# A change to a kernel

A Trainium2 kernel in Tile. Each change is traced through the code before it is run; then its result is given, and at the end why.

## The inputs

From the reference program:

~~~python
D_MODEL = 1024
BATCH = 1
SEQ = 1024
DEPTH = 2
GRID_W = 64
CTX_LEN = 256
N_EVEN = (DEPTH + 1) // 2
N_ODD = DEPTH // 2
D_FF = -(-8 * D_MODEL // (3 * 256)) * 256
RMS_EPS = 1e-6
FOURIER_CH = D_MODEL // 2
FOURIER_GROUPS = 4
FOURIER_GDIM = FOURIER_CH // FOURIER_GROUPS
HY_CH = D_MODEL - FOURIER_CH
HY_ORDER = 2
HY_SHORT = 3
HY_BANDS = 16
HY_EMB = 1 + 2 * HY_BANDS
HY_FILTER_HID = 64
HY_FAST_DECAY = 0.3
HY_SLOW_DECAY = 1.5
HY_DECAY_TARGET = 1e-2
AB_IN = FOURIER_CH + (HY_ORDER + 1) * HY_CH
NA_HEADS = 16
NA_HEAD_DIM = D_MODEL // NA_HEADS
NA_KH_MAX = 8
NA_KW = 16
NA_QCOLS = NA_KW
NA_KCOLS = 2 * NA_KW
kernel_name = "hybrid_fnet_hyena_natten_dit"
_drawn_inputs = setup_inputs
def setup_inputs(seed: int = 0) -> dict:
    key = jax.random.key(seed)
    ks = jax.random.split(key, 26)
    D = D_MODEL
    def nrm(k, shape, s):
        return jax.random.normal(k, shape, jnp.float32) * s
    return {
        "x": nrm(ks[0], (BATCH, SEQ, D), 1.0),
        "c": nrm(ks[1], (BATCH, D), 1.0),
        "ctx": nrm(ks[2], (BATCH, CTX_LEN, D), 1.0),
        "c_ctx": nrm(ks[3], (D,), 1.0),
        "ada_w": nrm(ks[4], (DEPTH, D, 6 * D), 0.5 * D ** -0.5),
        "ada_b": nrm(ks[5], (DEPTH, 6 * D), 0.02),
        "norm1_g": 1.0 + nrm(ks[6], (DEPTH, D), 0.02),
        "norm2_g": 1.0 + nrm(ks[7], (DEPTH, D), 0.02),
        "ffn_w_gate": nrm(ks[8], (DEPTH, D, D_FF), D ** -0.5),
        "ffn_w_up": nrm(ks[9], (DEPTH, D, D_FF), D ** -0.5),
        "ffn_w_down": nrm(ks[10], (DEPTH, D_FF, D), D_FF ** -0.5),
        "ab_w_in": nrm(ks[11], (N_EVEN, D, AB_IN), D ** -0.5),
        "ab_w_out": nrm(ks[12], (N_EVEN, FOURIER_CH + HY_CH, D), D ** -0.5),
        "hy_conv_w": nrm(ks[13], (N_EVEN, HY_SHORT, (HY_ORDER + 1) * HY_CH), HY_SHORT ** -0.5),
        "hy_conv_b": nrm(ks[14], (N_EVEN, (HY_ORDER + 1) * HY_CH), 0.02),
        "hy_f_w1": nrm(ks[15], (N_EVEN, HY_EMB, HY_FILTER_HID), HY_EMB ** -0.5),
        "hy_f_b1": nrm(ks[16], (N_EVEN, HY_FILTER_HID), 0.02),
        "hy_f_freq": 1.0 + nrm(ks[17], (N_EVEN, HY_FILTER_HID), 0.02),
        "hy_f_w2": nrm(ks[18], (N_EVEN, HY_FILTER_HID, HY_FILTER_HID), HY_FILTER_HID ** -0.5),
        "hy_f_b2": nrm(ks[19], (N_EVEN, HY_FILTER_HID), 0.02),
        "hy_f_w3": nrm(ks[20], (N_EVEN, HY_FILTER_HID, 2 * HY_ORDER * HY_CH), HY_FILTER_HID ** -0.5),
        "hy_bias": nrm(ks[21], (N_EVEN, HY_ORDER, HY_CH), 0.5),
        "na_w_qkv": nrm(ks[22], (N_ODD, D, 3 * D), D ** -0.5),
        "na_w_out": nrm(ks[23], (N_ODD, D, D), D ** -0.5),
        "na_rpb": nrm(ks[24], (N_ODD, NA_HEADS, 2 * NA_KH_MAX - 1, 2 * NA_KW - 1), 0.1),
        "final_g": 1.0 + nrm(ks[25], (D,), 0.02),
    }
def setup_inputs(seed=0):
    import zlib
    import numpy as np
    out = dict(_drawn_inputs(seed))
    spreads = {}
    factors = {'norm1_g': 8.0,
     'norm2_g': 6.653,
     'hy_conv_b': 8.0,
     'hy_f_w1': 3.333,
     'hy_f_b1': 8.0,
     'hy_f_freq': 8.0,
     'hy_f_w2': 2.947,
     'hy_f_b2': 8.0,
     'hy_f_w3': 3.165,
     'na_rpb': 8.0,
     'final_g': 2.813}
    for name, (base, spread) in spreads.items():
        noise = np.random.default_rng([zlib.crc32(name.encode()), seed]).standard_normal(out[name].shape)
        drawn = base * np.exp(spread * noise) if base else spread * noise
        out[name] = __import__('jax').numpy.asarray(drawn.astype(out[name].dtype))
    for name, factor in factors.items():
        out[name] = (out[name] * factor).astype(out[name].dtype)
    return out
~~~

## The kernel

This version passes the check below. Parts that the changes do not touch are left out, as marked.

~~~python
import math
from contextlib import ExitStack, nullcontext
import numpy as np
import concourse.bass as bass
import concourse.tile as tile
from concourse import mybir
from concourse.masks import make_identity
F32 = mybir.dt.float32
F32R = mybir.dt.float32r
F16 = mybir.dt.float16
BF16 = mybir.dt.bfloat16
AF = mybir.ActivationFunctionType
ALU = mybir.AluOpType
AX = mybir.AxisListType.X
MUL, ADD, SUB, MAX, MIN = ALU.mult, ALU.add, ALU.subtract, ALU.max, ALU.min
P = 128
D = 1024
KB = D // P
LAT = 1024
# ... lines 20 to 22 left out
NEG = -1.0e30
# ... lines 24 to 26 left out
OFF = {0: 0, 1: 512, 3: 512, 4: 768}
KSTART = (0, 8, 24, 32)
# ... lines 29 to 47 left out
def _blk(m):
    kk, n = m.shape
    return m.reshape(kk // P, P, n).transpose(1, 0, 2)
def hyena_consts(L):
    f = np.float32
    H = L // 2
# ... lines 54 to 92 left out
        for j, part in enumerate(_parts16(m)):
# ... lines 94 to 97 left out
def fourier_consts(L):
    H = L // 2
# ... lines 100 to 116 left out
    _, c, s, _ = fourier_consts(LAT)
    fc = np.zeros((2, 4, 2, P, 512), np.float32)
    for i, m in enumerate((c, s)):
        for j, part in enumerate(_hilo(m)):
            fc[i, :, j] = part.reshape(4, P, 512)
    out["fc_l"] = fc
    _, c, s, _ = fourier_consts(CTX)
# ... lines 124 to 162 left out
class Builder:
# ... lines 164 to 188 left out
    def S4(self, dt=F32, w=1024):
        return self.p4.tile([P, w], dt, tag="s4", name=self.nm("s4"))
    def S2(self, dt=F32, w=512):
        return self.p2.tile([P, w], dt, tag="s2", name=self.nm("s2"))
    def G(self, dt=F32, w=512):
        return self.pg.tile([P, w], dt, tag="g", name=self.nm("g"))
# ... lines 195 to 201 left out
    def PS(self):
        self.pk = (self.pk + 1) % self.banks
        return self.PQ() if self.pk >= 6 else self.pp.tile([P, 512], F32, tag="ps", name=self.nm("ps"))
    def PP(self):
        return self.pp.tile([P, 512], F32, tag="ps", name=self.nm("ps"))
# ... lines 207 to 216 left out
    def ldr(self, out, in_):
        self.last_ldr = self.nc.gpsimd.dma_start(out, in_).ins
    def tap(self, name, ap):
        if self.taps is not None and name in self.taps:
# ... lines 221 to 223 left out
    def mm(self, o, l, r, st, sp):
        self.nc.tensor.matmul(o, l, r, start=st, stop=sp)
    def split(self, src, hi, lo, pool=False):
        nc = self.nc
        self.last_hi = nc.scalar.copy(hi, src).ins
        eng = nc.gpsimd if pool else nc.vector
        self.last_lo = eng.tensor_tensor(lo, src, hi.bitcast(F32), SUB).ins
# ... lines 231 to 268 left out
        acc = {pc: self.PS() for pc in pcs}
# ... lines 270 to 279 left out
        for pc in (0, 1):
# ... lines 281 to 333 left out
        ps = self.PP()
# ... lines 335 to 408 left out
        if pc not in self.sq:
# ... lines 410 to 413 left out
    def rms_begin(self, pc, accs=None, c0=0):
# ... lines 415 to 417 left out
        ps = self.PS() if self.banks == 8 else self.PQ()
# ... lines 419 to 427 left out
    def rms_end(self, pc, c, copy=True):
# ... lines 429 to 433 left out
        ps = self.PS() if self.banks == 8 else self.PQ()
# ... lines 435 to 462 left out
        for pc, r in zip(pcs, self.rms(pcs)):
# ... lines 464 to 494 left out
        for sq, c0, cw in (("l", 0, 512), ("c", 512, 128)):
# ... lines 496 to 545 left out
    def filter_sum(self, sq, o, raw):
        nc = self.nc
        nb = 4 if sq == "l" else 1
        if sq == "l":
            acc = self.S4()
            for b in range(nb):
                t, x = acc if b == 0 else self.S4(), self.S4()
# ... lines 553 to 567 left out
        ps = self.PS()
# ... lines 569 to 577 left out
    def filter_spectrum(self, sq, o, raw):
# ... lines 579 to 587 left out
        nc.scalar.copy(fh[0][0:1, :], re[0:1, :])
        nc.vector.tensor_tensor(fh[1][0:1, :], re[0:1, :], fh[0][0:1, :].bitcast(F32), SUB)
        m0, m1 = self.mask[:, 0:1], self.mask[:, 1:2]
        fpi = self.PS()
        alt, one = self.alt[:, 2:4], self.alt[0:1, 0:2]
        fr0 = self.S2()
        def operands():
            for i in range(4):
                for b in range(nb):
# ... lines 597 to 607 left out
                    self.split(t, xh, xl)
                    yield xh, xl, self.cmat(2 * nb * P, a["ff_" + sq][i, b])
            yield None
        ops = operands()
        nxt = next(ops)
        for i in (0, 1, 2, 3):
            cls, eo = i % 2, i // 2
            accs = [self.PS() for _ in range(nb)]
            for b in range(nb):
# ... lines 617 to 621 left out
                nxt = next(ops)
# ... lines 623 to 636 left out
            for fb in range(nb):
# ... lines 638 to 641 left out
                nc.scalar.copy(t, accs[fb])
# ... lines 643 to 647 left out
        for _ in tot:
            pass
    def short_conv(self, acc, hb, inv):
# ... lines 651 to 656 left out
        for pc in (0, 1, 2):
# ... lines 658 to 660 left out
            nc.scalar.activation(t[:, :w], acc[pc][:, :w], AF.Identity, scale=w1, bias=bb)
# ... lines 662 to 666 left out
    def in_proj(self, u, fill):
# ... lines 668 to 676 left out
        sums, cols = self.sums_of, self.wcol
        staged, scales, ready = {}, {}, {}
        def stage(k):
            if k < 16:
                staged[k] = self.S4()
# ... lines 682 to 698 left out
        for k, nb in enumerate(order):
# ... lines 700 to 708 left out
            if nb < 4:
                self.p01 = [self.S2(), self.S2()]
                for pc in PCS:
                    t = self.S2(F32, 256) if pc == 2 else self.p01[pc]
                    w = WID[pc]
                    nc.scalar.mul(t[:, :w], acc[pc][:, :w], inv)
# ... lines 715 to 727 left out
            else:
                cb = hb - 8
                t = self.S4()
# ... lines 731 to 737 left out
    def hy_forward(self, sq, o):
        nc, a = self.nc, self.a
        PS, T = (self.PS, self.T) if sq == "l" else (self.PQ, self.T)
        nb = 4 if sq == "l" else 1
        H = nb * P
        ab = self.ab[sq]
        tr = {}
        for b in range(nb):
            for s in (0, 1):
                ps = PS()
# ... lines 748 to 751 left out
                self.split(ps, hi, lo)
# ... lines 753 to 755 left out
        for cls in (0, 1):
            for fb in range(nb):
                spec = []
                for i, s in ((cls, cls), (2 + cls, 1 - cls)):
                    mt = self.cmat(2 * H, a["vf_" + sq][i, fb], None, False)
                    mh, ml = mt[:, :H], mt[:, H:]
                    ps = PS()
                    for b in range(nb):
                        sl = slice(b * P, (b + 1) * P)
# ... lines 765 to 768 left out
                    spec.append(ps)
# ... lines 770 to 778 left out
                for kind, (x0, x1, op) in enumerate((((c, fr), (s, g), SUB), ((c, g), (s, fr2), ADD))):
# ... lines 780 to 783 left out
                    if nb == 4:
                        key = (kind, cls, fb // 2)
                        if key not in Y:
                            Y[key] = (self.S4(F32R), self.S4(F32R))
# ... lines 788 to 791 left out
                    self.split(t0, hi, lo)
                yield
    def hy_inverse(self, sq, o, y):
        nc, a = self.nc, self.a
        PS, T = (self.PS, self.T) if sq == "l" else (self.PQ, self.T)
        nb = 4 if sq == "l" else 1
        H = nb * P
# ... lines 799 to 802 left out
        for h in range(H // hw):
            if sq == "l":
                acc = [PS() for _ in range(4)]
            else:
                acc = [t[:, j:j + 256] for t in (PS(), PS()) for j in (0, 256)]
            mats = [(part, fi, i, fb) for part, fams in ((0, (0, 3)), (1, (1, 2))) for fi, i in enumerate(fams)
                    for fb in range(0, nb, 2)]
            ms = {}
            def product(part, fi, i, fb, cb):
                kind, cls = (0, i) if i < 2 else (1, i - 2)
                cs = slice(cb * P, (cb + 1) * P)
                for f in range(fb, min(fb + 2, nb)):
                    m = ms[(i, fb)][:, (f % 2) * 512:(f % 2) * 512 + 512]
                    if nb == 4:
                        yh, yl = (q[:, (f % 2) * 512:(f % 2) * 512 + 512][:, cs] for q in Y[(kind, cls, f // 2)])
                        first, last = fi == 0 and f == 0, fi == 1 and f == nb - 1
                        sl = slice(part * 256, part * 256 + 256)
                    else:
                        yh, yl = (q[:, cs] for q in Y[(kind, cls, 0)])
                        first, last = fi == 0 and part == 0, fi == 1 and part == 1
                        sl = slice(0, 256)
                    self.mm(acc[cb][:, sl], yh, m[:, 0:256], first, False)
                    self.mm(acc[cb][:, sl], yh, m[:, 256:512], False, False)
                    self.mm(acc[cb][:, sl], yl, m[:, 0:256], False, last)
            for part, fi, i, fb in mats:
                ms[(i, fb)] = self.cmat(min(nb, 2) * 512, a["vi_" + sq][h, i, :, fb:fb + min(nb, 2)],
                                        lambda t: t.rearrange("p (f c) -> p f c", c=512), False, True)
                if sq == "l":
                    for cb in range(4):
                        product(part, fi, i, fb, cb)
# ... lines 833 to 838 left out
            for cb in range(4):
# ... lines 840 to 860 left out
                else:
                    b = 4 + cb
                    for src, st, rev in ((v[:, :hw], n0, False), (v[:, hw:2 * hw], m0, True)):
# ... lines 864 to 870 left out
                        self.split(src, hi, lo)
                if sq == "c" and cb % 2:
                    yield
    def folded(self, p0, p1, H, q, qn, po_eng):
        nc = self.nc
        pe, po, pm = self.T(), self.T(), self.T(F32, 129)
        rv = p1[:, 1:H][:, ::-1]
        nc.vector.tensor_tensor(pe[:, 1:H], p0[:, 1:H], rv, ADD)
        nc.vector.tensor_tensor(pe[:, 0:1], p0[:, 0:1], p1[:, 0:1], ADD)
        po_eng.tensor_tensor(po[:, 1:H], p0[:, 1:H], rv, SUB)
# ... lines 881 to 884 left out
        nc.vector.tensor_reduce(q, pv[:, 0], axis=AX, op=ADD)
        nc.vector.tensor_reduce(qn, pv[:, 1], axis=AX, op=ADD)
        prs = []
        for src, w in ((pe, H), (po, H), (pm, P)):
            hi, lo = self.S2(F32R, w), self.S2(F32R, w)
            self.split(src[:, :w], hi, lo)
            prs.append((hi, lo))
        return prs
    def channels(self, prs, cg, nb, PS):
        outs = []
        for src, off, nbk in ((prs[0], 0, nb), (prs[1], 128, nb), (prs[2], 0, 1)):
            dh, dl = self.S2(F32R, nbk * P), self.S2(F32R, nbk * P)
            for b0 in range(0, nbk, 2):
                bs = range(b0, min(b0 + 2, nbk))
                ps = PS()
                for b in bs:
                    o = ps[:, (b - b0) * 256:(b - b0) * 256 + 256]
                    sl = slice(b * P, (b + 1) * P)
# ... lines 903 to 908 left out
                self.split(v, dv[0], dv[1])
            outs.append((dh, dl))
        return outs
    def fourier_load(self, sq):
        cg = self.S2(F32R)
        self.ldr(cg[:, :256], self.a["cg_" + sq][0])
        self.ldr(cg[:, 256:], self.a["cg_" + sq][1])
# ... lines 916 to 918 left out
    def middle(self, cgf, q, qn, mid, PS):
        nc = self.nc
        nc.vector.tensor_tensor(q, q, qn, SUB)
        ps = PS()
        self.mm(ps[:, 0:4], cgf, q, True, True)
        nc.vector.tensor_copy(mid, ps[:, 0:4])
    def fourier_front(self):
# ... lines 926 to 929 left out
        for g in range(4):
            new = self.folded(*self.p01, 512, q[:, g:g + 1], qn[:, g:g + 1], self.nc.gpsimd)
            yield
            if prs is not None:
# ... lines 934 to 936 left out
        self.middle(cgf, q, qn, self.mid, self.PS)
    def fourier_send(self, prs, cg, g):
        c = 0
        for parts in self.channels(prs, cg, 4, self.PS):
            for t in parts:
                w = t.shape[1]
                self.ldr(self.fd[g][:, c:c + w], t.bitcast(F32))
                c += w
        yield
    def fourier_out(self, oe, oo, raw, H, T):
# ... lines 947 to 949 left out
        nc.scalar.copy(so[:, :H], oo)
# ... lines 951 to 958 left out
    def fourier_l(self, y):
        nc, a = self.nc, self.a
        mats, ops = {}, {}
        def load_ops(g):
# ... lines 963 to 965 left out
            ops[g] = (t[0:2], t[2:4], (t[4][:, :P], t[4][:, P:]))
        load_ops(0)
        yield
        for i in (0, 1):
            for b in range(4):
                m = self.S4(F32R)
                self.ldr(m[:, :512], a["fc_l"][i, b, 0])
                self.ldr(m[:, 512:], a["fc_l"][i, b, 1])
# ... lines 974 to 976 left out
        for g in range(4):
            ae, ao, am = ops.pop(g)
            ye, yo = self.PS(), self.PS()
            for b in range(4):
                sl = slice(b * P, (b + 1) * P)
                m = mats[(0, b)]
                if b == 0:
                    for j, (xh, xl) in ((0, (ae[0][:, sl], ae[1][:, sl])), (1, am)):
                        c0 = slice(j * 256, j * 256 + 256)
                        c1 = slice(512 + j * 256, 512 + j * 256 + 256)
                        self.mm(ye[:, c0], xh, m[:, c0], j == 0, False)
                        self.mm(ye[:, c0], xl, m[:, c0], False, False)
                        self.mm(ye[:, c0], xh, m[:, c1], False, False)
# ... lines 990 to 999 left out
            raw = self.S4()
# ... lines 1001 to 1003 left out
            for pc in (0, 1):
                self.split(raw[:, 512 * pc:512 * pc + 512], y.ap(0, g, pc), y.ap(1, g, pc))
            yield
    def fourier_c(self, y):
# ... lines 1008 to 1010 left out
        for i in range(3):
            m = self.S2(F32R)
            self.ldr(m[:, :256], a["fc_c"][i, 0])
            self.ldr(m[:, 256:], a["fc_c"][i, 1])
            mats[i] = m
        raws = []
        for g in range(4):
# ... lines 1018 to 1030 left out
            raws.append(raw)
            yield
        self.middle(cgf, q, qn, mid, self.PQ)
        for g in range(4):
            nc.vector.tensor_copy(raws[g][:, P:P + 1], mid[:, g:g + 1])
            self.split(raws[g][:, :256], y.ap(0, g, 2), y.ap(1, g, 2))
    def out_proj(self, wname, y, groups, h, l, m, after, fill):
# ... lines 1038 to 1040 left out
        def fetch():
            if todo:
                ready.append(self.weights(a[wname][todo.pop(0)]))
# ... lines 1044 to 1056 left out
    def pair(self, key):
        if self.spare is None:
            t = self.S4(F16, 2048)
# ... lines 1060 to 1069 left out
    def operand_scale(self, l, m, conds):
# ... lines 1071 to 1075 left out
        for c in conds:
            for k in (0, 1):
                j = 2 * c + k
                sl = slice((m + k) * 8, (m + k) * 8 + 8)
                nc.vector.tensor_reduce(v[:, j:j + 1], self.ada[(l, c)][:, sl], axis=AX, op=MAX,
# ... lines 1081 to 1097 left out
    def qkv_sums(self):
        a = self.a
        self.qs = self.C(44)
# ... lines 1101 to 1104 left out
        for j, k in enumerate((32, 33, 34, 35, *range(32), *range(36, 44))):
            t = self.S4()
            self.ldr(t, src[k])
            self.abs_sums([t], self.qs[:, k:k + 1])
# ... lines 1109 to 1111 left out
    def first_scales(self, l):
        keys = [(l, i, m) for i in range(l + 1) for m in (0, 1)]
        n, k = len(keys), 3 * len(self.wsc)
        q = self.qs[:, 32 + 4 * l:36 + 8 * l]
        s, inv = self.scale_cols(q, self.wcol, k, n)
        for j, key in enumerate(keys):
            self.wsc[key] = (s[:, j:j + 1], inv[:, j:j + 1])
    def qkv_scales(self):
        nc = self.nc
        bounds = self.over_partitions(self.qs[:, :32].rearrange("p (i k) -> p i k", k=1))
        t = self.C(8)
        nc.vector.tensor_reduce(t[:, :4], bounds.rearrange("p (i k) -> p i k", k=8), axis=AX, op=MAX)
# ... lines 1124 to 1131 left out
        self.qinv, self.oinv = c[:, 0:1], c[:, 1:2]
    def over_partitions(self, sums):
# ... lines 1134 to 1136 left out
        with self.nc.allow_low_precision(reason="a bound, within a factor of two"):
            self.nc.vector.tensor_reduce(sb, sums, axis=AX, op=ADD)
        ps = self.PS()
# ... lines 1140 to 1145 left out
    def scale_cols(self, sums, cols, k, n=1):
        nc = self.nc
        ps = self.over_partitions(sums.rearrange("p (i k) -> p i k", i=n))
# ... lines 1149 to 1153 left out
    def wino_first(self, h, l, m, r):
        nc = self.nc
        self.X, self.raw, self.spare = {}, {}, None
        for j in range(4):
            for b in (j, j + 4):
# ... lines 1159 to 1162 left out
                nc.scalar.activation(hi, t, AF.Identity, bias=sh)
# ... lines 1164 to 1166 left out
    def wino_second(self, h, l, m, r):
# ... lines 1168 to 1171 left out
        def out(key, j, src):
            hi, lo = self.pair((key, j))
            nc.scalar.copy(hi, src)
# ... lines 1175 to 1180 left out
        for j in range(4):
# ... lines 1182 to 1185 left out
            ts.append([t11, t12, None, t21])
# ... lines 1187 to 1205 left out
        for j in range(4):
# ... lines 1207 to 1209 left out
            nc.scalar.activation(hi, t22, AF.Identity, bias=sh)
# ... lines 1211 to 1217 left out
    def wino_weights(self, key, done=None, half=None):
# ... lines 1219 to 1223 left out
        if half is not None:
            for x in src:
                for c in (0, 512):
                    st.append(half())
                    self.ld(st[-1], x[:, c:c + 512])
            a11, a12, a21, a22 = st
        else:
            st = [self.pw.tile([P, 1024], F32, tag="ws", name=self.nm("ws")), self.S4()]
# ... lines 1232 to 1238 left out
        w = self.first_row(st[0], scale) if done is None else done
# ... lines 1240 to 1254 left out
        op("S4", s4)
        yield w
    def wino_steps(self, w, tile, ctile=None):
        nc = self.nc
        def prod(ps, a, b, first):
            for j in range(4):
                (wh, wl), (xh, xl) = w[a], self.X[(b, j)]
                sl = slice(j * P, (j + 1) * P)
                for x, y in ((wh, xh), (wh, xl), (wl, xh)):
                    nc.tensor.matmul(ps, x[:, sl], y, start=first and j == 0 and x is wh and y is xh,
                                     stop=j == 3 and x is wl, skip_group_check=True)
        def snap(ps, tile=tile):
            t = tile()
            nc.scalar.copy(t, ps)
            return t
        pa = self.PS()
# ... lines 1271 to 1273 left out
        pc = self.PS()
# ... lines 1275 to 1277 left out
        pb = self.PS()
# ... lines 1279 to 1289 left out
        prod(pb, "S4", "B22", False)
# ... lines 1291 to 1300 left out
    def ffn(self, l, u, h, hs, second, after, keep=None, begun={}):
# ... lines 1302 to 1304 left out
        sops = [{k: self.DR([P, 512]) for k in ("S1", "S2", "S3", "S4")} for _ in range(n2)]
        hidc = [self.DR([P, 2, 256]) for _ in range(n2 if u is not None else 0)]
        nh = n2 - 2
        sums_of = self.sums_of
        def sums(i):
# ... lines 1310 to 1321 left out
            for k, x in (("S1", a22), ("S2", a11), ("S3", a21), ("S4", a12)):
                self.ldr(sops[i][k], x)
# ... lines 1324 to 1326 left out
        if u is not None:
            for fb in range(NFB):
# ... lines 1329 to 1337 left out
                self.ldr(hidc[fb // 2][:, fb % 2], t[:, :256])
# ... lines 1339 to 1344 left out
        def finish(i, gate):
# ... lines 1346 to 1357 left out
            for k, t in zip(BOPS, (b11, b21, t2, t1, b12, b22, t4)):
                self.ldr(bops[i][k], t)
        prev = None
        waiting = {}
        def fetch(i, m):
            b = begun.get((i, m))
            if i < n2 and (b is None or not b.whole):
# ... lines 1365 to 1368 left out
        for i in range(n2):
            g, up = begun.get((i, 0)), begun.get((i, 1))
            if g is None or not g.whole:
# ... lines 1372 to 1375 left out
            if g is None:
                g = Steps(self.wino_steps(w, self.G))
                g.to(1)
            if prev is not None:
# ... lines 1380 to 1383 left out
            if up is None:
# ... lines 1385 to 1405 left out
            t = self.G()
# ... lines 1407 to 1418 left out
    def down_scales(self, l, n):
        nc = self.nc
        dc = self.C(8)
        big, sw, sh, both, inv = dc[:, 0:2], dc[:, 2:3], dc[:, 3:4], dc[:, 4:5], dc[:, 5:6]
        bounds = self.over_partitions(self.sums_of.rearrange("p (i k) -> p i k", k=4))
        nc.vector.tensor_reduce(big[:, 0:1], bounds[:, :n], axis=AX, op=MAX)
        nc.vector.tensor_reduce(big[:, 1:2], bounds[:, n:], axis=AX, op=MAX)
        nc.vector.tensor_scalar(big, big, 1e-30, None, op0=MAX)
        nc.vector.reciprocal(dc[:, 2:4], big)
        nc.vector.tensor_tensor(both, sw, sh, MUL)
# ... lines 1429 to 1431 left out
        return sw, sh, both, gcol
    def down(self, l, scales, bops, sops, hidc, hs, h, todo, after, keep):
# ... lines 1434 to 1437 left out
        sw, sh, both, gcol = scales
        def operands(asrc, bsrc, last):
            f = self.S4()
# ... lines 1441 to 1443 left out
            if last:
                hi, lo = self.S4(F32R), self.S4(F32R)
                nc.scalar.activation(hi[:, :512], fa, AF.Copy, scale=both)
                nc.scalar.copy(hi[:, 512:], fb)
                nc.vector.scalar_tensor_tensor(lo[:, :512], fa, both, hi[:, :512].bitcast(F32), op0=MUL, op1=SUB)
                nc.vector.tensor_tensor(lo[:, 512:], fb, hi[:, 512:].bitcast(F32), SUB)
            else:
                t = self.S4(F16, 2048)
# ... lines 1452 to 1455 left out
        def prods(acc, ops, j, c0, c1, first, last):
            hi, lo = ops
            sl = slice(j * P, (j + 1) * P)
            xs = slice(512 + c0, 512 + c1)
            for k, (x, y) in enumerate(((hi, hi), (hi, lo), (lo, hi))):
                m = nc.tensor.matmul(acc[j][:, c0:c1], x[:, sl], y[:, xs], start=first and k == 0, stop=last and k == 2,
                                     skip_group_check=True)
            return m.ins
        def load_h(nbs, pc):
            for nb in nbs:
                if pc < 2 or nb % 2 == 0:
                    t = self.S2()
                    if pc < 2:
                        self.ldr(t, hs[nb][:, pc * 512:pc * 512 + 512])
                        h.put(0, nb, pc, t)
                    else:
                        for k in (0, 1):
                            self.ldr(t[:, k * 256:k * 256 + 256], hs[nb + k][:, 1024:])
                            h.put(0, nb + k, 2, t[:, k * 256:k * 256 + 256])
        def evict(acc, r, j, pc, final):
            nb = 4 * r + j
            n = WID[pc]
            c0 = OFF[pc] % 512 if pc > 2 else 0
            t = h.ap(0, nb, pc)
            nc.vector.scalar_tensor_tensor(t, acc[j][:, c0:c0 + n], gcol[:, nb:nb + 1], t, op0=MUL, op1=ADD)
# ... lines 1481 to 1484 left out
            elif final and j < 3:
                x = self.TK()
                nc.scalar.activation(x[:, :n], t, AF.Square)
                sq = self.sq[1][0][:, c0:c0 + n]
# ... lines 1489 to 1491 left out
        seq = (("A11", "B11", 0, 1, False), ("A12", "B21", 0, 1, True), ("S2", "T2", 0, 0, False), ("S1", "T1", 1, 0, False),
               ("S3", "T3", 1, 0, True), ("S4", "B22", 0, 0, True), ("A22", "T4", 1, 1, True))
# ... lines 1494 to 1498 left out
        for p, (ak, bk, r, pc, final) in enumerate(seq):
            acc = sets[p % 2]
            late = []
            for i in range(n2):
# ... lines 1503 to 1512 left out
                ops = operands(src, bops[i][bk], i >= n2 - 2)
                if p == 6 and i >= n2 - (4 if l else 3):
                    late.append((i, ops))
                else:
                    with self.follow(end):
                        for j in range(4):
                            m = prods(acc, ops, j, 0, 512, p in (0, 1, 3) and i == 0, i == n2 - 1)
# ... lines 1520 to 1522 left out
            for q in (3, 4) if l == 1 and p == 6 else (pc,):
                for j in range(4):
                    c0 = OFF.get(q, 0) % 512 if q > 2 else 0
                    for i, ops in late:
                        prods(acc, ops, j, c0, c0 + WID[q], False, i == n2 - 1)
# ... lines 1528 to 1535 left out
        if l == 0:
# ... lines 1537 to 1540 left out
            for kb in range(NFB):
# ... lines 1542 to 1546 left out
                with self.follow(self.last_ldr):
                    self.ldr(f, hidc[kb // 2][:, kb % 2])
                self.split(f, t[:, :256], t[:, 256:])
                f = self.pw.tile([P, 1024], F32, tag="ws", name=self.nm("ws")) if kb % 3 < 2 else self.S4()
                wh, wl = self.pair1()
                self.ld(f.rearrange("p (r k) -> p r k", r=2), w[kb].rearrange("r p k -> p r k"))
                self.split(f, wh, wl)
# ... lines 1554 to 1568 left out
    def halves_ahead(self):
        self.halves = {}
        self.first_scales(1)
        for b in range(KB):
            for n in ("wk", "wq"):
                st, t = self.S4(), self.S4(F16, 2048)
# ... lines 1575 to 1577 left out
                self.ldr(d, t)
                yield
        for b in range(KB):
            st, t = self.S4(), self.S4(F16, 2048)
# ... lines 1582 to 1584 left out
            self.ldr(d, t)
            yield
        nc = self.nc
        for i in (0, 1):
            for m in (0, 1):
                key = (1, i, m)
                st = [self.S4(), self.S4()]
# ... lines 1592 to 1596 left out
                t = self.S4(F16, 2048)
                self.half_split(st[0], scale, t[:, :1024], t[:, 1024:])
                self.ldr(d[0], t)
                def op(k, x):
                    t = self.S2(F16, 1024)
                    self.half_split(x, scale, t[:, :512], t[:, 512:])
                    self.ldr(d[1 + k, :, :1024], t)
# ... lines 1604 to 1622 left out
    def weights_ahead(self, key, w):
        for k, n in enumerate(("S2", "S1", "S3", "A22", "S4")):
# ... lines 1625 to 1627 left out
        for _ in range(3):
# ... lines 1629 to 1634 left out
    def values(self, u):
# ... lines 1636 to 1638 left out
        for tbs in ((0, 1, 2, 3), (4, 5, 6, 7, 8, 9)):
            for ch in range(2):
                acc = {tb: self.PS() for tb in tbs}
# ... lines 1642 to 1653 left out
                    yield
                for tb in tbs:
                    t = self.T()
                    nc.scalar.copy(t, acc[tb])
                    nc.vector.tensor_reduce(mx[:, ch * 10 + tb:ch * 10 + tb + 1], t, axis=AX, op=MAX,
                                            apply_absolute_value=True)
                    self.ld(self.vd[tb * P:(tb + 1) * P, ch * 512:(ch + 1) * 512], t)
        m1, m2 = self.C(1), self.C(1)
        self.vs, self.vsi = self.C(1), self.C(1)
        nc.vector.tensor_reduce(m1, mx, axis=AX, op=MAX)
        nc.gpsimd.partition_all_reduce(m2, m1, channels=P, reduce_op=bass.bass_isa.ReduceOp.max)
        nc.vector.tensor_scalar(m2, m2, 1e-30, None, op0=MAX)
        nc.vector.reciprocal(m1, m2)
        nc.vector.tensor_scalar(self.vs, m1, 8192.0, None, op0=MUL)
        nc.vector.tensor_scalar(self.vsi, m2, 1.0 / 8192.0, self.oinv, op0=MUL, op1=MUL)
        self.g2col = self.C(8)
# ... lines 1670 to 1676 stand in the diff
            acc[pc] = self.PQ()
            for kb in range(KB):
                for w, part in ((wh, 0), (wh, 1), (wl, 0)):
                    self.mm(acc[pc][:, :WID[pc]], w[:, kb * P:(kb + 1) * P], view(u.ap(part, kb, pc)),
                            kb == 0 and w is wh and part == 0, kb == KB - 1 and w is wl)
                yield WID[pc] / 1024
        def by_chunk(x):
            return x.rearrange("p (r h c) -> p h r c", r=8, h=4)
        def value(c):
            st = self.T()
            w = 512 if c < 4 else 256
            if c < 4:
                src = self.vd[0:LAT].rearrange("(g r w) c -> r w g c", g=4, r=4)
                for r in range(4):
                    self.ld(st[r * 32:r * 32 + 32].rearrange("p (g c) -> p g c", g=4),
                            src[r, KSTART[c]:KSTART[c] + 32, :, pr * P:(pr + 1) * P])
            else:
                self.ld(st[:, :w].rearrange("p (j c) -> p j c", j=2),
                        self.vd[LAT:LAT + CTX, pr * P:(pr + 1) * P].rearrange("(j p) c -> p j c", j=2))
            n = w // 64
            t = self.S4(F16, 2048) if c < 4 else self.S2(F16, 1024)
            v = t[:, :66 * n].rearrange("p (k c) -> p k c", c=66)
            lo = t[:, 66 * n:130 * n]
            src = st[:, :w].rearrange("p (k c) -> p k c", c=64)
            nc.gpsimd.memset(v[:, :, 64:65], 1.0)
            nc.scalar.activation(v[:, :, :64], src, AF.Copy, scale=self.vs)
            nc.vector.scalar_tensor_tensor(lo.rearrange("p (k c) -> p k c", c=64), src, self.vs, v[:, :, :64],
                                           op0=MUL, op1=SUB)
            vt.append((v, lo))
        if pr == 0:
            self.aw = self.halves_of("wk", 0)
        acc = {}
        wk = self.aw
        for pc in (0, 1, 2):
            for i, s in enumerate(lin(*wk, pc, acc)):
                if i == 3:
                    value(len(vt))
                if pc == 1 and i == 6:
# ... lines 1715 to 1730 stand in the diff
                if i == 3:
                    value(len(vt))
# ... lines 1733 to 1757 stand in the diff
        self.banks = 6
        n = sum(self.attn_prep(0, u))
        prep = (x for pr in range(1, 9) for x in (self.attn_prep(pr, u) if pr < 8 else fill))
        load = (x for pr in range(8) for x in self.attn_load(pr))
        items, done = [], 0
        ahead = 1
        for k in range(64 + ahead):
            it = next(load, None)
            if it is not None:
                items.append(it)
            for stage in range(3):
                i = k - ahead - stage
                if 0 <= i < 64:
                    next(items[i], None)
                while done < (k * 3 + stage + 5) * n / 24:
                    done += next(prep)
        for it in items[-2:]:
            for _ in it:
                pass
# ... lines 1777 to 1803 stand in the diff
        nc.vector.tensor_reduce(cm, pctx.rearrange("p (i k) -> p i k", i=2), axis=AX, op=MIN)
        pc = self.T()
        for i in (0, 1):
            nc.vector.tensor_tensor_reduce(bias[i], loc[i][:, :384], bias[i], -1.0, cm[:, i:i + 1], ADD, MIN,
                                           mx[:, i:i + 1])
            nc.scalar.activation(pc[:, i * 256:i * 256 + 256], pctx[:, i * 256:i * 256 + 256], AF.Exp,
# ... lines 1810 to 1816 stand in the diff
            nc.gpsimd.tensor_tensor(lies[:, 512:], pc, lies[:, :512], SUB)
            nc.sync.dma_start_transpose(t.rearrange("p (j q) -> p j q", q=P), lies)
            pts[0] = t
        for k, src, n in ((1, bias[0], 3), (0, pc, 4), (2, bias[1], 3)):
            if k == 0 and turned:
                continue
            ps = self.PS()
            for j in range(n):
                nc.tensor.transpose(ps[:, j * P:(j + 1) * P], src[:, j * P:(j + 1) * P], self.ident)
            t = self.S2(F16, 1024)
            w = n * P
            nc.scalar.copy(t[:, :w], ps[:, :w])
            nc.vector.tensor_tensor(t[:, 512:512 + w], ps[:, :w], t[:, :w], SUB)
            pts[k] = t
        yield
        o = self.PS()
# ... lines 1833 to 1845 stand in the diff
                v, vl = vt[cv][0][:, k, :65], vt[cv][1][:, k * 64:k * 64 + 64]
                self.mm(oo, ph, v, n == 0, False)
                self.mm(oo[:, :64], ph, vl, False, False)
# ... lines 1849 to 1858 stand in the diff
        ps = self.PS()
        for c in range(4):
            nc.tensor.transpose(ps[:, c * P:(c + 1) * P], osb[:, c * P:(c + 1) * P], self.ident)
        t = self.TK(F16, 1024)
        nc.scalar.copy(t[:, :512], ps)
        nc.vector.tensor_tensor(t[:, 512:], ps, t[:, :512], SUB)
        self.ldr(self.od[pr][hf], t)
    def load_x(self, pc):
        a = self.a
        if pc == 2:
            tiles = []
            for i in range(4):
                t = self.S2()
                self.ld(t, a["ctx_t"][i])
                tiles += [t[:, :256], t[:, 256:]]
            return tiles
        tiles = []
        for b in range(KB):
            t = self.S2()
            self.ld(t, a["x_t"][b][:, pc * 512:pc * 512 + 512])
            tiles.append(t)
        return tiles
    def run(self):
# ... lines 1882 to 1894 left out
        def norms():
            rows = []
            for i in (8, 9, 0, 1, 2, 3, 4, 5, 6, 7):
                rows.append((i, self.S4()))
                self.ld(rows[-1][1], a["x_row"][i])
            yield
            sq = self.C(10)
            with self.follow(self.last_hi):
                for i, t in rows:
                    nc.scalar.activation(t, t, AF.Square, accum_out=sq[:, i:i + 1])
            nc.scalar.activation(sq, sq, AF.Sqrt, scale=1.0 / D, bias=self.eps)
            nc.vector.reciprocal(sq, sq)
            yield
            for pc in PCS:
                w = WID[pc]
                t = self.T()
                for j in range(w // P):
                    i = OFF.get(pc, LAT) // P + j
                    nc.scalar.mul(t[:, j * P:(j + 1) * P], self.ident, sq[:, i:i + 1])
                ps = self.PS()
                self.mm(ps[:, :w], self.ones, t[:, :w], True, True)
                rs[pc] = self.S2()
                nc.scalar.copy(rs[pc][:, :w], ps[:, :w])
# ... lines 1918 to 1950 left out
        for _ in range(4):
# ... lines 1952 to 1954 left out
        for i, _ in enumerate(fr):
# ... lines 1956 to 1961 left out
        for i, _ in enumerate(self.filter_spectrum("l", 0, raws["l"][0])):
# ... lines 1963 to 1976 left out
        for _ in filt:
# ... lines 1978 to 1999 left out
        for i, _ in enumerate(self.hy_inverse("l", 1, y)):
# ... lines 2001 to 2019 left out
        def spill(h, hs, pcs):
            for pc in pcs:
                for b in range(KB):
                    self.ldr(hs[b][:, pc * 512:pc * 512 + WID[pc]], h.ap(0, b, pc))
        rest = []
        def after1(pcs):
# ... lines 2026 to 2036 left out
            else:
                rest.append(self.rms((1,))[0])
# ... lines 2039 to 2043 left out
        hd = [self.DR([P, LAT]) for _ in range(KB)]
# ... lines 2045 to 2056 left out
        self.ffn(0, uf, h3, hs0, (x for r in rest for x in self.wino_second(h, 0, 3, r)), after2, hd)
# ... lines 2058 to 2061 left out
        for i, _ in enumerate(self.values(u1)):
# ... lines 2063 to 2068 left out
        def load_o(b, pcs, load=None):
            if 0 in pcs:
                ot[b] = self.S4(F16, 2048)
            for pc in pcs:
                t = ot[b][:, pc * 1024:pc * 1024 + 1024]
                (load or self.ldr)(t, self.od[b][pc])
                for part in (0, 1):
                    o.put(part, b, pc, t[:, part * 512:part * 512 + 512])
# ... lines 2077 to 2079 left out
        def load_h2(nb, pc):
            t = self.S2()
            self.ldr(t, hd[nb][:, pc * 512:pc * 512 + 512])
# ... lines 2083 to 2085 left out
        def first_part(pc):
            for nb in range(KB):
                wh, wl = (self.pw.tile([P, 1024], F16, tag=g, name=self.nm(g)) for g in ("wh", "wl"))
                for k, x in enumerate((wh, wl)):
                    (self.ld if pc else self.ldr)(x[:, :768], self.halves[("w_out2", nb)][:, k * 1024:k * 1024 + 768])
                acc = self.PQ() if pc == 0 else self.PS()
                for kb in range(6):
# ... lines 2093 to 2099 left out
                    for w, part in ((wh, 0), (wh, 1), (wl, 0)):
                        self.mm(acc, w[:, kb * P:(kb + 1) * P], by_row(o.ap(part, kb, pc)),
                                kb == 0 and w is wh and part == 0, kb == 5 and w is wl)
# ... lines 2103 to 2120 left out
        for i, _ in enumerate(first_part(1)):
            if i == 2:
                c = self.rms_begin(0)
            if i == 5:
                first = self.wino_first(h2, 1, 3, self.rms_end(0, c))
            if i > 5 and i % 3 == 1:
                next(first, None)
        last_part(1)
        spill(h2, hs1, (1,))
        def scale_out(pc, r):
            w = WID[pc]
            n = 512 // w
            for b0 in range(0, KB, n):
                t = self.G()
# ... lines 2135 to 2138 left out
                (self.ldr if pc == 0 or b0 % 4 else self.ld)(
# ... lines 2140 to 2143 left out
        def after4(pc):
# ... lines 2145 to 2149 left out
            c0 = (pc - 3) * 256
            sq = self.TK()
            nc.scalar.activation(sq[:, c0:c0 + 256], h4.ap(0, KB - 1, pc), AF.Square)
            yield from scale_out(pc, self.rms_end(pc, self.rms_begin(pc, [self.sq[1][0], sq], c0), False))
        begun = {(0, 0): self.wino_begin(1, 0, 0, self.G)}
# ... lines 2155 to 2157 left out
        begun[(1, 0)] = self.wino_begin(1, 1, 0, self.G, self.TK)
        begun[(1, 1)] = self.wino_begin(1, 1, 1, self.TK, self.S2)
        self.ffn(1, None, h4, hs1, self.wino_second(h2, 1, 3, r1), after4, begun=begun)
def host_layout(i):
# ... lines 2162 to 2169 left out
    o["cond"] = np.stack([f["c"].reshape(KB, P), f["c_ctx"].reshape(KB, P)], axis=1).transpose(2, 0, 1).reshape(P, 16)
# ... lines 2171 to 2193 left out
    o["mlpv"] = np.stack([np.tile(f[k][0], 2) for k in ("hy_f_b1", "hy_f_b2", "hy_f_freq")], axis=1)
    o["w3"] = np.concatenate([f["hy_f_w3"][0]] * 2, axis=0)
    cw = np.concatenate([f["hy_conv_w"][0], f["hy_conv_b"]], axis=0)
# ... lines 2197 to 2199 left out
    bias = np.full((16, 2, 4, P, 384), NEG, np.float32)
    for hf in range(2):
        for r in range(8):
            row = 8 * hf + r
            rs = min(max(row - 4, 0), 8)
            for c in range(4):
                for w in range(16):
                    qc = 16 * c + w
                    ws = min(max(qc - 8, 0), 48)
                    for kr in range(rs, rs + 8):
                        c0 = (kr - 4 * hf) * 32 + ws - KSTART[c]
                        dc = ws - qc + 15
                        bias[:, hf, c, r * 16 + w, c0:c0 + 16] = rpb[:, kr - row + 7, dc:dc + 16]
    o["bias"] = bias
# ... lines 2214 to 2231 left out
~~~

## The check

Each version is built for the chip and then run in the instruction-level simulator with its race detector on. The run must end, and the outputs must be finite and agree with the reference within bounds. A version can fail by a data race, a semaphore race, a deadlock, NaN or inf, wrong values, a read of memory that it has not written, or a refusal by the build. The simulator fills memory that was never written with NaN and refuses most reads of bytes that still belong to an earlier tile. Tile gives a tile its slot at its first write; tiles of one tag take their slots in the order in which the code first writes them, while other ready work may be reordered; a deadlock over slots is found when the kernel is built.

## Change 1, to the kernel above

~~~diff
--- before.py
+++ after.py
@@ -1670,7 +1670,7 @@
         nc.vector.tensor_scalar(self.g2col, self.ada[(1, 0)][:, 16:24], self.vsi, None, op0=MUL)
     def attn_prep(self, pr, u):
         nc, a = self.nc, self.a
-        kk = [self.S4(F32R), self.S4(F32R)]
+        kh, kl = self.S4(F32R), self.S4(F32R)
         kc = self.S2(F32R)
         qs, vt = {}, []
         def lin(wh, wl, pc, acc, view=lambda x: x):
@@ -1715,16 +1715,12 @@
                     wq = self.halves_of("wq", pr)
                 yield s
             w = WID[pc]
-            for hd in (0, 1):
-                own, other = slice(hd * 64, hd * 64 + 64), slice(64 - hd * 64, 128 - hd * 64)
-                dst = kk[hd][:, pc * 512:pc * 512 + w] if pc < 2 else kc[:, hd * 256:hd * 256 + 256]
-                if pc < 2:
-                    nc.scalar.copy(dst[own], acc[pc][own, :w])
-                    nc.vector.tensor_tensor(dst[other], acc[pc][own, :w], dst[own].bitcast(F32), SUB)
-                else:
-                    nc.scalar.mul(dst[own], acc[pc][own, :w], -1.0)
-                    nc.vector.scalar_tensor_tensor(dst[other], acc[pc][own, :w], -1.0, dst[own].bitcast(F32),
-                                                   op0=MUL, op1=SUB)
+            if pc < 2:
+                self.split(acc[pc], *(t[:, pc * 512:pc * 512 + w] for t in (kh, kl)))
+            else:
+                nc.scalar.mul(kc[:, :w], acc[pc][:, :w], -1.0)
+                nc.vector.scalar_tensor_tensor(kc[:, w:], acc[pc][:, :w], -1.0, kc[:, :w].bitcast(F32),
+                                               op0=MUL, op1=SUB)
         nxt = None
         for pc in (0, 1):
             for i, s in enumerate(lin(*wq, pc, acc, by_chunk)):
@@ -1733,25 +1729,19 @@
                 if pc == 1 and i == 3 and pr < 7:
                     nxt = self.halves_of("wk", pr + 1)
                 yield s
-            for hd in (0, 1):
-                own, other = slice(hd * 64, hd * 64 + 64), slice(64 - hd * 64, 128 - hd * 64)
-                qh, ql = self.S2(F32R), self.S2(F32R)
-                nc.scalar.mul(qh[own], acc[pc][own], self.qinv[own])
-                nc.vector.scalar_tensor_tensor(ql[own], acc[pc][own], self.qinv[own], qh[own].bitcast(F32), op0=MUL, op1=SUB)
-                for t in (qh, ql):
-                    self.ldr(t[other].bitcast(F32), t[own].bitcast(F32))
-                qs[(hd, pc)] = (qh, ql)
+            qh, ql = self.S2(F32R), self.S2(F32R)
+            nc.scalar.mul(qh, acc[pc], self.qinv)
+            nc.vector.scalar_tensor_tensor(ql, acc[pc], self.qinv, qh.bitcast(F32), op0=MUL, op1=SUB)
+            qs[pc] = (qh, ql)
         self.aw = nxt
-        self.prep[pr] = (qs, kk, kc, vt)
+        self.prep[pr] = (qs, (kh, kl), (kc[:, :256], kc[:, 256:]), vt)
         yield 0.1
     def attn_load(self, pr):
         qs, kk, kc, vt = self.prep[pr]
         for hf in (0, 1):
             osb = {}
-            for hd in (0, 1):
-                for c0 in (0, 2):
-                    yield self.attn_item(pr * 2 + hd, hd, hf, c0, qs[(hd, hf)], kk[hd], kc[:, hd * 256:hd * 256 + 256], vt,
-                                         osb, pr if hd == 1 and c0 == 2 else None)
+            for c in range(4):
+                yield self.attn_item(pr, hf, c, qs[hf], kk, kc, vt, osb)
     def attention(self, u, fill):
         self.prep = {}
         self.od = [[self.DR([P, LAT], F16) for _ in range(2)] for _ in range(8)]
@@ -1777,27 +1767,29 @@
         self.banks = 8
         for _ in prep:
             pass
-    def attn_item(self, head, hd, hf, c0, qs, kk, kc, vt, osb, out):
+    def attn_item(self, pr, hf, c, qs, kk, kc, vt, osb):
         nc, a = self.nc, self.a
-        rlo = 4 * hf
-        bias, loc = [], []
+        rows = [slice(hd * 64, hd * 64 + 64) for hd in (0, 1)]
+        bias = []
+        for hd in (0, 1):
+            b = self.G(F32, 384)
+            self.ldr(b, a["bias"][pr * 2 + hd, hf, c])
+            bias.append(b)
         pctx = self.PS()
-        for i in (0, 1):
-            c = c0 + i
-            b = self.G(F32, 384)
-            self.ldr(b, a["bias"][head, hf, c])
-            bias.append(b)
-            q = [t[:, c * P:(c + 1) * P] for t in qs]
-            for part in (0, 1):
-                self.mm(pctx[:, i * 256:i * 256 + 256], q[part], kc, part == 0, part == 1)
-        for i in (0, 1):
-            c = c0 + i
-            q = [t[:, c * P:(c + 1) * P] for t in qs]
-            ps = self.PS()
-            for part in (0, 1):
-                kv = kk.rearrange("p (r w) -> p r w", w=64)[:, rlo:rlo + 12, KSTART[c]:KSTART[c] + 32]
-                self.mm(ps[:, :384], q[part], kv, part == 0, part == 1)
-            loc.append(ps)
+        loc = [self.PS(), self.PS()]
+        q = [t[:, c * P:(c + 1) * P] for t in qs]
+        def score(hd, local, x, y):
+            r = rows[hd]
+            if local:
+                o = loc[hd][:, :384]
+                k = kk[y][r].rearrange("p (r w) -> p r w", w=64)[:, 4 * hf:4 * hf + 12, KSTART[c]:KSTART[c] + 32]
+            else:
+                o, k = pctx[:, hd * 256:hd * 256 + 256], kc[y][r]
+            self.mm(o, q[x][r], k, x == 0 and y == 0, x == 1)
+        for first in (0, 1):
+            for x, y in ((0, 0), (0, 1), (1, 0)):
+                for hd in (0, 1):
+                    score(hd, hd != first, x, y)
         yield
         st = self.pt.tile([P, 16], F32, tag="st", name=self.nm("st"))
         cm, mx, rv = (st[:, 2 * i:2 * i + 2] for i in range(3))
@@ -1810,7 +1802,7 @@
                                  bias=mx[:, i:i + 1], scale=-1.0)
             nc.scalar.activation(bias[i], bias[i], AF.Exp, bias=mx[:, i:i + 1], scale=-1.0)
         pts = [None] * 3
-        turned = 8 * (head // 2) + 4 * hf + 2 * hd + c0 // 2 < 52
+        turned = 8 * pr + 4 * hf + c < 52
         if turned:
             lies, t = self.S2(F16, 1024), self.S2(F16, 1024)
             nc.scalar.copy(lies[:, :512], pc)
@@ -1833,13 +1825,12 @@
         if hf not in osb:
             osb[hf] = self.S2()
         for i in (0, 1):
-            c = c0 + i
             ops = []
             for g in range(3):
                 gg = hf + g
-                ops.append((pts[1 + i], g, c, 2 * gg + hd))
+                ops.append((pts[1 + i], g, c, 2 * gg + i))
             for j in range(2):
-                ops.append((pts[0], 2 * i + j, 4, 2 * j + hd))
+                ops.append((pts[0], 2 * i + j, 4, 2 * j + i))
             oo = o[:, i * 65:(i + 1) * 65]
             for n, (t, j, cv, k) in enumerate(ops):
                 ph, pl = t[:, j * P:(j + 1) * P], t[:, 512 + j * P:512 + (j + 1) * P]
@@ -1849,10 +1840,10 @@
                 self.mm(oo, pl, v, False, n == 4)
         both = o[:, :130].rearrange("p (i c) -> p i c", c=65)
         nc.vector.reciprocal(rv, both[:, :, 64])
-        nc.vector.tensor_tensor(osb[hf][:, c0 * P:c0 * P + 256].rearrange("p (i q) -> p i q", i=2)[:, :, hd * 64:hd * 64 + 64],
-                                both[:, :, :64], rv.unsqueeze(2).to_broadcast([P, 2, 64]), MUL)
-        if out is not None:
-            self.attn_out(out, hf, osb[hf])
+        nc.vector.tensor_tensor(osb[hf][:, c * P:(c + 1) * P].rearrange("p (i d) -> p i d", i=2), both[:, :, :64],
+                                rv.unsqueeze(2).to_broadcast([P, 2, 64]), MUL)
+        if c == 3:
+            self.attn_out(pr, hf, osb[hf])
         yield
     def attn_out(self, pr, hf, osb):
         nc = self.nc
~~~

### Trace

1. The hunks, in order.
- 1670: `kk` becomes `kh, kl`, two `s4` tiles as before.
- 1715: the key eviction becomes `self.split` over 128 partitions into `kh`, `kl`; `kc[:, :256]` is the negated high part, `kc[:, 256:]` the low part, both heads.
- 1729: one `qh, ql` pair per `pc` instead of two; the `ldr` copies between partition halves go; `self.prep[pr]` changes shape.
- `attn_load`: an item is (pr, hf, c) and holds both heads; still 8 per `pr`.
- 1767: `attn_item` takes two `G` biases, `pctx`, two `loc` tiles; scores are K=64 matmuls on `rows[hd]`.
- 1802: `turned` is re-indexed.
- 1825: the value index uses `i` as head.
- 1840: `osb` is written at `c * P`; `attn_out` runs at `c == 3`.

2. Keys. Are all bytes written before the scores read them? For pc 0 and 1, `w` is 512, as `pc * 512:pc * 512 + w` and the 1024-wide `S4` require; `split` writes `kh`, `kl` columns 0:512 and 512:1024 on 128 partitions. For pc 2, the old `dst` was 256 wide against `acc[pc][own, :w]`, so `w` = 256 and `kc[:, :w]`, `kc[:, w:]` fill the 512 columns. `split` runs on ScalarE and VectorE (`pool=False`), one PSUM input each. Both inputs now start at partition 0. Everything is written.

3. Queries. `nc.scalar.mul(qh, acc[pc], self.qinv)` and the following `scalar_tensor_tensor` cover [128, 512]. `self.qinv` is `c[:, 0:1]`; the old code read it on both `own` halves, so all 128 rows are defined. The removed DMAs take only their own completion waits. The `s2` demand falls from 8 to 4 tiles per `pr`. All four items of one `hf` read `qs[hf]`, so its two slots are held to the last of them, as the old hd 1 pair was.

4. Arithmetic. Old: rows `own` held kh, rows `other` held kl, q duplicated, giving (qh+ql)(kh+kl). New: (0,0), (0,1), (1,0) give qh·kh + qh·kl + ql·kh. The dropped ql·kl is a product of two residuals, second order in the rounding. Shapes: lhsT `q[x][r]` [64, 128], rhs [64, 12, 32] = 384 columns or [64, 256]; both operands start at partition 0 or both at 64; the output has 128 partitions.

5. Issue order of `score(hd, hd != first, x, y)`. With `first` = 0, hd 0 is context and hd 1 is local:
- m1: hd0, rows 0:64, `pctx[:, 0:256]`, start; m2: hd1, rows 64:128, `loc[1]`, start;
- m3/m4: (0,1); m5: hd0 `pctx`, stop; m6: hd1 `loc[1]`, stop.

With `first` = 1, hd 0 is local and hd 1 is context:
- m7: hd0, rows 0:64, `loc[0]`, start; m8: hd1, rows 64:128, `pctx[:, 256:512]`, start;
- m9 to m12 alternate likewise.

Neighbouring matmuls always target different banks. `loc[0]` is written by rows 0:64 only, `loc[1]` by rows 64:128 only.

6. Written-bits of `pctx`. Does m8's start spoil hd 0's sum? The Trainium skill, "PSUM — Partial Sum Buffer", states that a first matmul clears the bits of the whole bank on the written quadrants but leaves the data. The hd 0 group closed at m5 and nothing adds to columns 0:256 later. m10 and m12 add on columns whose bits m8 set. The values hold.

7. Row tiles in `pctx`. This one [P, 512] fp32 tile is one 2 KiB bank. m1, m3, m5 write it from row tile 0 and m8, m10, m12 from row tile 64, all on the four quadrants. In the old code every matmul into `pctx` had K=128, so this pairing is new. The same PSUM page states that different row tiles may not access one bank at the same time, that software must synchronise them, and that two such writes raised the collision error. What separates m5 from m8? Only m6 and m7 on the TensorE queue. The columns 0:256 and 256:512 are disjoint, so no data dependency joins the two. Two TensorE instructions get queue order only from Tile, which does not cover row tiles in one bank. No semaphore, `follow` or barrier is printed between them.

8. Does queue order close it anyway? The Trainium skill, "TensorE: Matmul & The Clock Gate", states that matmuls start and end in program order, while matmuls on different row groups overlap, starting about 4 ns apart. End order gives m5 ends before m8 ends, not before m8 starts. m7 shares m5's rows and m8 shares m6's rows, and the alternation is evidently built on that: m8 follows m6, which ends after m5. But back-to-back matmuls on the same rows overlap drain with fill, so m8 can be streaming while m6 drains, and the separation from m5's writes rests on timing (384 columns of m6 against the drain of m5), not on a wait. The pair m5/m8 is therefore unordered by any synchronisation, on the very first item (pr 0, hf 0, c 0) and on all 64. Across items a reused bank waits for its ScalarE and VectorE readers, which orders those writes.

9. PSUM slots. An item still takes three `PS()` for scores. `pctx`, `loc[0]`, `loc[1]` are now first written in the order `pctx`, `loc[1]`, `loc[0]`; slots follow first write, and all three are released by the next stage as before. With `self.banks = 6`, `pk` stays below 6, so all come from tag `ps`. The count is unchanged and no new cycle appears.

10. Softmax stage. `cm[:, i]` reduces `pctx` half i, now head i; `bias[i]` is `a["bias"][pr * 2 + i, hf, c]` and pairs with `loc[i]`. For pr 7, hf 1, c 3: heads 14, 15, key rows 4:16, columns 32:64, in bounds. `turned` runs 0 to 63 with item order: item 51 is turned, 52 is not.

11. Values and output. `k = 2 * gg + i`: hf 1, g 2, i 1 gives 7 of 8; context `2 * j + i` reaches 3 of 4; `vt[c]` matches `KSTART[c]`. `pts[0]` block `2 * i + j` is head i. `osb[hf][:, c*128 + i*64 + d]` is the old layout; c 0 to 3 fill 512 columns, and c 3 is the last item of its `hf`, so `attn_out` reads a complete tile.

12. Weighing. Indices, coverage, written-bits and precision close. The one open point is step 7: two row tiles write one PSUM bank with only queue order and two intervening matmuls between them. The interleaving makes a real overlap unlikely and leaves a fair chance of a pass, but no printed wait closes it. The forecast is a PSUM bank conflict on `pctx`, met in the first attention item.

Verdict before the run: it fails with a data race (chance of passing: 45 in 100).

### Result

The version failed with a data race.

~~~text
PsumBankConflict: PSUM bank conflict (core 0): PE WRITE(ps_3848_17793) and the earlier PE WRITE(ps_3848_17793) both use PSUM bank 3, partitions 0-31, and nothing orders them: the earlier instruction is PE instruction #13466 and engine PE is only synchronized with PE instructions through #13395. PSUM collision: two Tensor Engine matmuls from different row tiles (stationary operands at SBUF partitions 0 and 64, tiling mode 64x128) write the same PSUM bank quadrant (partitions 0-127 and 0-127) without ordering. The PE array runs different row tiles of one tiling mode concurrently; on trn2 this is NRT error 1004 (PSUM_COLLISION) at 4 or more fp32 columns per matmul and silently wrong sums at 1-2 columns.
Prior Instruction I-17800 :  PE Matmult out=[dt.float32@ps_3848_17793_set:[[512, 128], [1, 256]]] in=[dt.float32r@s2_3813_17546_set:[[512, 64], [1, 256]], dt.float32r@s2_3831_17698_set:[[512, 64], [1, 128]]] start_tensor_calc=False stop_tensor_calc=True tile_size=(64, 128) tile_position=(0, 0) 
Current Instruction I-17803 :  PE Matmult out=[dt.float32@ps_3848_17793_set+256:[[512, 128], [1, 256]]] in=[dt.float32r@s2_3813_17546_set+32768:[[512, 64], [1, 256]], dt.float32r@s2_3830_17697_set+32768:[[512, 64], [1, 128]]] start_tensor_calc=True stop_tensor_calc=False tile_size=(64, 128) tile_position=(64, 0) 
~~~

## Trying a fix

Step 7 found it. I-17800 is m5, tile_position (0, 0), stopping `pctx[:, 0:256]`; I-17803 is m8, (64, 0), starting columns 256:512 of that `ps_3848_17793`, bank 3. PE is synchronized only through #13395, before #13466. Each head's context scores need their own bank.

~~~diff
--- before.py
+++ after.py
@@ -1776,5 +1776,5 @@
             self.ldr(b, a["bias"][pr * 2 + hd, hf, c])
             bias.append(b)
-        pctx = self.PS()
+        pctx = [self.PS(), self.PS()]
         loc = [self.PS(), self.PS()]
         q = [t[:, c * P:(c + 1) * P] for t in qs]
@@ -1785,5 +1785,5 @@
                 k = kk[y][r].rearrange("p (r w) -> p r w", w=64)[:, 4 * hf:4 * hf + 12, KSTART[c]:KSTART[c] + 32]
             else:
-                o, k = pctx[:, hd * 256:hd * 256 + 256], kc[y][r]
+                o, k = pctx[hd][:, :256], kc[y][r]
             self.mm(o, q[x][r], k, x == 0 and y == 0, x == 1)
         for first in (0, 1):
@@ -1794,10 +1794,11 @@
         st = self.pt.tile([P, 16], F32, tag="st", name=self.nm("st"))
         cm, mx, rv = (st[:, 2 * i:2 * i + 2] for i in range(3))
-        nc.vector.tensor_reduce(cm, pctx.rearrange("p (i k) -> p i k", i=2), axis=AX, op=MIN)
+        for i in (0, 1):
+            nc.vector.tensor_reduce(cm[:, i:i + 1], pctx[i][:, :256], axis=AX, op=MIN)
         pc = self.T()
         for i in (0, 1):
             nc.vector.tensor_tensor_reduce(bias[i], loc[i][:, :384], bias[i], -1.0, cm[:, i:i + 1], ADD, MIN,
                                            mx[:, i:i + 1])
-            nc.scalar.activation(pc[:, i * 256:i * 256 + 256], pctx[:, i * 256:i * 256 + 256], AF.Exp,
+            nc.scalar.activation(pc[:, i * 256:i * 256 + 256], pctx[i][:, :256], AF.Exp,
                                  bias=mx[:, i:i + 1], scale=-1.0)
             nc.scalar.activation(bias[i], bias[i], AF.Exp, bias=mx[:, i:i + 1], scale=-1.0)
~~~

Each score bank now has one row tile, and reuse waits for its readers. The risk is slots: four `ps` tiles per item, so two items want eight, likely of six. The next item's scores then wait for the previous softmax, which needs no new `ps` tile; its transposes come later in tag order. The printed prep uses `PQ`. No cycle is evident, though the left-out pool sizes and `fill` leave a deadlock possible. A pass is likelier. Chance of passing: 77 in 100.

The patched version passed the check.

The run confirms that one bank per head's context scores removes the conflict and that four `ps` tiles per item build without deadlock; the patched version was not run on a chip. The patch cures the fault, adds no wait between the two heads' scores, and keeps the whole change. It takes one more `ps` slot per item. The printed `loc` tiles were already separate. The pool size of six was a guess; the lines that set it and define `fill` are left out, so it is the build, not the printed code, that shows the slots suffice.

## Why change 1 failed

The rule comes from the message and from the Trainium skill, "PSUM — Partial Sum Buffer", which agree: different row tiles of one tiling mode may not write the same quadrant of one bank at once, and software must order them. Before the change, every matmul into `pctx` used all 128 rows, one row tile.

On a chip an overlap at 256 columns raises error 1004, by the same page; whether two intervening matmuls prevent the overlap is timing, not run.

The trace in hindsight. The forecast was right. Steps 5 and 7 decided it and hold: they name the pair in `pctx` that the message prints. Steps 2 and 3 inferred `WID[pc]` and the rows of `self.qinv`, which left-out lines define, from their printed uses; the patched version changes nothing there and passed. Step 12's "makes a real overlap unlikely" was a guess about chip timing, not run; the result settles that the check refuses queue order alone between row tiles in one bank, here with two other matmuls between them, so the doubt that left a fair chance of a pass falls.

To carry over. When a change cuts matmuls to part of the rows, as here to K=64 on partition halves, list each PSUM tile with the row tiles that write it. Two row tiles of one tiling mode that write the same quadrant of one bank need separate banks, or a wait or an explicit drain between them, even at disjoint columns with other matmuls between them.
